# A change to a kernel

A Trainium2 kernel in Tile for eight cores. Each change is traced through the code before it is run; then its result is given, and at the end why.

## The inputs

From the reference program:

~~~python
D_MODEL = 1024
BATCH = 1
SEQ = 1024
DEPTH = 2
N_A = DEPTH // 2
N_B = DEPTH - N_A
HEAD_DIM = 64
MIX_WIDTH = D_MODEL
MEM_LEN = 256
MEM_HEADS = 4
MEM_WIDTH = MEM_HEADS * HEAD_DIM
MAIN_WIDTH = MIX_WIDTH - MEM_WIDTH
POOL_WINDOWS = (2, 4, 8, 16)
POOL_GROUPS = len(POOL_WINDOWS)
POOL_GROUP_DIM = MAIN_WIDTH // POOL_GROUPS
SWA_Q_HEADS = MAIN_WIDTH // HEAD_DIM
SWA_KV_HEADS = 4
SWA_GROUP = SWA_Q_HEADS // SWA_KV_HEADS
KV_WIDTH = 2 * SWA_KV_HEADS * HEAD_DIM
MEM_KV_WIDTH = 2 * MEM_WIDTH
WINDOW = 128
BLOCK = 128
D_FF = 4 * D_MODEL
EPS = 1e-6
kernel_name = "yoco_pool_swa_sink_hybrid"
_drawn_inputs = setup_float32
def setup_float32(seed: int = 0) -> dict:
    key = jax.random.key(0)
    ks = jax.random.split(key, 20)
    f32 = jnp.float32
    def nrm(k, shape, scale):
        return jax.random.normal(k, shape, f32) * scale
    def gain(k, shape):
        return 1.0 + 0.02 * jax.random.normal(k, shape, f32)
    return {
        "x": nrm(ks[0], (BATCH, SEQ, D_MODEL), 1.0),
        "mem": nrm(ks[1], (BATCH, MEM_LEN, D_MODEL), 1.0),
        "norm_mix": gain(ks[2], (DEPTH, D_MODEL)),
        "w_in": nrm(ks[3], (DEPTH, D_MODEL, MIX_WIDTH), D_MODEL ** -0.5),
        "pool_w": nrm(ks[4], (N_A, POOL_GROUPS, POOL_GROUP_DIM, POOL_GROUP_DIM), POOL_GROUP_DIM ** -0.5),
        "pool_scale": gain(ks[5], (N_A, MAIN_WIDTH)),
        "kv_norm": gain(ks[6], (D_MODEL,)),
        "w_kv": nrm(ks[7], (D_MODEL, KV_WIDTH), D_MODEL ** -0.5),
        "k_norm": gain(ks[8], (HEAD_DIM,)),
        "q_norm": gain(ks[9], (N_B, HEAD_DIM)),
        "sinks": nrm(ks[10], (N_B, SWA_Q_HEADS), 0.5),
        "mem_norm": gain(ks[11], (DEPTH, D_MODEL)),
        "w_mem_kv": nrm(ks[12], (DEPTH, D_MODEL, MEM_KV_WIDTH), D_MODEL ** -0.5),
        "mem_q_norm": gain(ks[13], (DEPTH, HEAD_DIM)),
        "mem_k_norm": gain(ks[14], (DEPTH, HEAD_DIM)),
        "w_out": nrm(ks[15], (DEPTH, MIX_WIDTH, D_MODEL), MIX_WIDTH ** -0.5),
        "norm_mlp": gain(ks[16], (DEPTH, D_MODEL)),
        "w_up": nrm(ks[17], (DEPTH, D_MODEL, D_FF), D_MODEL ** -0.5),
        "w_down": nrm(ks[18], (DEPTH, D_FF, D_MODEL), D_FF ** -0.5),
    }
def setup_float32(seed=0):
    import zlib
    import numpy as np
    out = dict(_drawn_inputs(seed))
    spreads = {}
    factors = {'norm_mix': 3.985,
     'pool_scale': 4.198,
     'kv_norm': 8.0,
     'k_norm': 8.0,
     'q_norm': 8.0,
     'sinks': 200.0,
     'mem_norm': 8.0,
     'mem_q_norm': 8.0,
     'mem_k_norm': 8.0,
     'norm_mlp': 2.696}
    for name, (base, spread) in spreads.items():
        noise = np.random.default_rng([zlib.crc32(name.encode()), seed]).standard_normal(out[name].shape)
        drawn = base * np.exp(spread * noise) if base else spread * noise
        out[name] = __import__('jax').numpy.asarray(drawn.astype(out[name].dtype))
    for name, factor in factors.items():
        out[name] = (out[name] * factor).astype(out[name].dtype)
    return out
def setup_inputs():
    return {k: jnp.asarray(v).astype(jnp.bfloat16) for k, v in setup_float32(0).items()}
~~~

## The kernel

This version passes the check below. Parts that the changes do not touch are left out, as marked.

~~~python
from contextlib import ExitStack
from concourse import bass, mybir
from concourse.libnrt import PhysicalAddress
from concourse.replica_groups import get_dma_mask_from_physical, logical_to_physical_core_id
F32 = mybir.dt.float32
F16 = mybir.dt.float16
BF = mybir.dt.bfloat16
ACT = mybir.ActivationFunctionType
OP = mybir.AluOpType
AX = mybir.AxisListType
EPS = 1e-6
NEG = -1.0e30
def input_shard_spec():
    return {
        "w_up": (None, None, "hbm"),
        "w_down": (None, "hbm", None),
        "pool_w": (None, "hbm", None, None),
        "pool_scale": (None, "hbm"),
        "sinks": (None, "hbm"),
    }
def kernel(tc, ins, outs):
    with ExitStack() as es:
        _body(tc, ins, outs, es)
def _body(tc, ins, outs, es):
    nc = tc.nc
    pe, dve, act, gp, sp = nc.tensor, nc.vector, nc.scalar, nc.gpsimd, nc.sync
    out = outs[0]
    cst = es.enter_context(tc.sbuf_pool(name="cst", bufs=1))
    wts = es.enter_context(tc.sbuf_pool(name="wts", bufs=1))
    per = es.enter_context(tc.sbuf_pool(name="per", bufs=1))
    wk = es.enter_context(tc.sbuf_pool(name="wk", bufs=2))
    ps = es.enter_context(tc.psum_pool(name="ps", bufs=2))
    def mm_ps(name):
        return ps.tile([128, 512], F32, name=name, tag="mm", bufs=6)
    def at_ps(name):
        return ps.tile([128, 512], F32, name=name, tag="mm", bufs=6)
    def tr_ps(name):
        return ps.tile([128, 8, 128], F16, name=name, tag="tr", bufs=2)
# ... lines 39 to 41 left out
    recvs = {(k, b, n): per.tile([128, 512], F16, name=f"rc_{k}{b}{n}") for k in "od" for b in (1, 0) for n in (0, 1)}
    kvp = [per.tile([128, 512], F16, name=f"kvp{i}") for i in range(3)]
    gat = [per.tile([128, 3, 1024], BF, name=f"gat{b}") for b in range(2)]
    NX = 21
    slot = [0]
    wi = [wts.tile([128, 8, 384], BF, name="wi0", tag="wi"), None]
    wq = [wts.tile([128, 8, 128], BF, name="wq0", tag="wq"), None]
    wmk = [wts.tile([128, 8, 2, 128], BF, name="wmk0", tag="wmk0"), wts.tile([128, 8, 2, 128], BF, name="wmk1")]
    wo = [wts.tile([128, 4, 1024], BF, name="wo0", tag="wo"), None]
    wb = wts.tile([128, 4, 384], BF, name="wb")
    grow = cst.tile([32, 128], BF, name="grow")
    grow2 = cst.tile([70, 128], BF, name="grow2")
    G_MIX, G_MEM = (0, 8), (16, 24)
    G_MLP, G_KV, G_PS, G_MQ, G_MK, G_Q, G_K = (32, 40), 48, 56, 96, 98, 100, 101
    act.dma_start(out=grow[0:16, :], in_=ins["norm_mix"][:, :].rearrange("l (c p) -> (l c) p", p=128))
    act.dma_start(out=grow[16:32, :], in_=ins["mem_norm"][:, :].rearrange("l (c p) -> (l c) p", p=128))
    xs = [per.tile([128, 1024], BF, name=f"x{b}", tag=f"xk{b}") for b in range(2)]
    xh = per.tile([16, 1024], BF, name="xh", tag="fin0")
    mem_sb = [per.tile([128, 1024], BF, name=f"mem{c}", tag=f"z{c}") for c in range(2)]
    x = ins["x"]
    for c in range(2):
        act.dma_start(out=mem_sb[c][:], in_=ins["mem"][0, 128 * c:128 * c + 128, :])
    for b in (1, 0):
        sp.dma_start(out=xs[b][:], in_=x[0, bass.ds(g_ * 256 + 128 * b, 128), :])
    sp.dma_start(out=xh[:], in_=x[0, bass.ds((g_ * 256 + 1008) % 1024, 16), :])
    ids = cst.tile([128, 8], F32, name="ids")
    gp.iota(ids[:], [[1, 8]], base=0, channel_multiplier=0, allow_small_or_imprecise_dtypes=True)
    par = cst.tile([128, 4, 2], F32, name="par")
    gp.iota(par[:], [[0, 4], [1, 2]], base=0, channel_multiplier=0, allow_small_or_imprecise_dtypes=True)
    idc = cst.tile([128, 2], F32, name="idc")
    eps = cst.tile([128, 1], F32, name="eps")
    gp.memset(eps[:], EPS)
    ident = cst.tile([128, 128], F16, name="ident")
    gp.memset(ident[:], 1.0)
    gp.affine_select(out=ident[:], in_=ident[:], pattern=[[-1, 128]], compare_op=OP.is_equal, fill=0.0,
                     base=0, channel_multiplier=1)
    identb = cst.tile([128, 128], BF, name="identb")
    gp.tensor_copy(out=identb[:], in_=ident[:])
    gp.tensor_copy(out=idc[:, 0:1], in_=ids[:, bass.ds(pid, 1)])
    gp.tensor_copy(out=idc[:, 1:2], in_=par[:].rearrange("p a b -> p (a b)")[:, bass.ds(pid, 1)])
    iot = cst.tile([128, 128], F32, name="iot")
    gp.iota(iot[:], [[1, 128]], base=0, channel_multiplier=-1, allow_small_or_imprecise_dtypes=True)
    tok1 = cst.tile([128, 16], F32, name="tok1")
    gp.iota(tok1[:], [[1, 16]], base=1, channel_multiplier=0, allow_small_or_imprecise_dtypes=True)
    gp.memset(grow2[0:64, :], 0.0)
    gp.memset(wb[:], 0.0)
    act.preload_act_table_set("natural_log_exp_and_others")
    inflight = []
    ahead = [8]
    def load(out_, in_):
        depth = ahead[0]
        d = sp.dma_start(out=out_, in_=in_)
        inflight.append(d)
        if len(inflight) > depth:
            tc.add_manual_dep(d.ins, inflight[-1 - depth].ins.name,
                              mybir.DependencyInfo(mybir.DependencyClass.Sync, mybir.DependencyReason.DATA),
                              reason="bounded queue ahead of the exchanges")
    def load_wi(l):
        v = ins["w_in"][l].rearrange("(c p) n -> p c n", p=128)
        if l == 0:
            load(wi[l][:], v[:, :, bass.ds(t_ * 384, 384)])
        else:
            wi[1] = wts.tile([128, 8, 384], BF, name="wi1", tag="wi")
            wq[1] = wts.tile([128, 8, 128], BF, name="wq1", tag="wq")
            for i in range(3):
                for a in range(2):
                    load(wi[1][:, :, 128 * i + 64 * a:128 * i + 64 * a + 64], v[:, :, bass.ds(t_ * 384 + 192 * a + 64 * i, 64)])
        load(wq[l][:], v[:, :, bass.ds(t_ * 128 + 768, 128)])
    def load_pair_cols(dst, src):
        v = src.rearrange("(c p) n -> p c n", p=128)
        for a in range(2):
            load(dst[:, :, a, :], v[:, :, bass.ds(t_ * 128 + 256 * a, 128)])
    def load_wo(l):
        v = ins["w_out"][l]
        if l == 1:
            wo[1] = wts.tile([128, 4, 1024], BF, name="wo1", tag="wo")
        if l == 0:
            load(wo[l][:, 0:3, :], v[bass.ds(t_ * 384, 384), :].rearrange("(c p) n -> p c n", p=128))
        else:
            for a in range(2):
                load(wo[l][64 * a:64 * a + 64, 0:3, :], v[bass.ds(t_ * 384 + 192 * a, 192), :].rearrange("(c p) n -> p c n", p=64))
        load(wo[l][:, 3, :], v[bass.ds(t_ * 128 + 768, 128), :])
    wu = [[None] * 8, [None] * 8]
    wd = [[None] * 8, [None] * 8]
    def load_up(l):
        v = ins["w_up"][l].rearrange("(c p) n -> p c n", p=128)
        for i in range(8):
            wu[l][i] = wts.tile([128, 8, 256], BF, name=f"wu{l}_{i}", tag=f"wu{i}")
            load(wu[l][i][:], v[:, :, 256 * i:256 * i + 256])
    def load_down(l):
        v = ins["w_down"][l].rearrange("(i c p) n -> i p c n", p=128, c=2)
        for i in range(8):
            wd[l][i] = wts.tile([128, 2, 1024], BF, name=f"wd{l}_{i}", tag=f"wd{i}")
            load(wd[l][i][:], v[i])
    load_wi(0)
    load_pair_cols(wmk[0], ins["w_mem_kv"][0])
    pw = ins["pool_w"][0]
    load(wb[:, 0, 0:192], pw[0, 0:128, :])
    load(wb[0:64, 1, 0:192], pw[0, 128:192, :])
    load(wb[64:128, 2, 192:384], pw[1, 0:64, :])
    load(wb[:, 3, 192:384], pw[1, 64:192, :])
    load_wo(0)
    ahead[0] = 3
    load_up(0)
    load_down(0)
    load_pair_cols(wmk[1], ins["w_mem_kv"][1])
    coll = []
    def xchg(dst, src, step, exp_ns=1500):
        i = slot[0]
        slot[0] += 1
        for arm in tc.SwitchCoreId([mybir.EngineType.Pool], n=128):
            L = arm.logical
# ... lines 154 to 162 left out
    def gather(b, n, src):
        i = slot[0]
        slot[0] += 1
        for arm in tc.SwitchCoreId([mybir.EngineType.Pool], n=128):
            L = arm.logical
# ... lines 168 to 174 left out
            if r == 0:
                tot = sum(get_dma_mask_from_physical(logical_to_physical_core_id(base + q), tgt).bit_count()
                          for q in range(2 + n, 8, 2))
                coll[0].wait_inc(coll[0].sems[i], tot, acquire=[gat[b][:, :, 512 * n:512 * n + 512]], expected_ns=2000)
    gc1 = cst.tile([128, 32], F32, name="gc1")
    gc2 = cst.tile([128, 70], F32, name="gc2")
    kg = cst.tile([128, 3], F32, name="kg")
    def gain_tables():
        dve.tensor_copy(out=grow2[64:70, 64:128], in_=grow2[64:70, 0:64])
        gt2_ps = ps.tile([128, 128], BF, name="gt2_ps", tag="tr", bufs=2)
        pe.transpose(gt2_ps[:, 0:70], grow2[:], identb[0:70, 0:70])
        dve.tensor_copy(out=gc2[:], in_=gt2_ps[:, 0:70])
        dve.scalar_tensor_tensor(out=kg[:, 0:2], in0=gcol(G_MQ, 2), scalar=0.125, in1=gcol(G_MK, 2),
                                 op0=OP.mult, op1=OP.mult)
        dve.scalar_tensor_tensor(out=kg[:, 2:3], in0=gcol(G_Q, 1), scalar=0.125, in1=gcol(G_K, 1),
                                 op0=OP.mult, op1=OP.mult)
    def gcol(base, cnt):
        return gc1[:, base:base + cnt] if base < 32 else gc2[:, base - 32:base - 32 + cnt]
    def gb(base, n=128, cnt=8):
        return gcol(base, cnt).unsqueeze(2).to_broadcast([128, cnt, n])
    def small(name, n=1):
        return wk.tile([128, n], F32, name=name, tag=name, bufs=4)
    uid = [0]
    def keep(n=1):
        uid[0] += 1
        return cst.tile([128, n], F32, name=f"k{uid[0]}")
    class Stats:
        def __init__(self, n=128):
            self.n, self.ss, self.t = n, keep(2), {}
        def half(self, src, i):
            n = self.n
            junk = wk.tile([128, 512], BF, name="junk", tag="junk", bufs=1)
            act.activation(out=junk[0:n, :], in_=src[:, 512 * i:512 * i + 512], func=ACT.Square, scale=1.0 / 32,
                           accum_out=self.ss[0:n, i:i + 1])
        def close(self):
            n = self.n
            ms, ln = self.t["ms"], self.t["ln"] = keep(), keep()
            dve.tensor_tensor(out=ms[0:n, :], in0=self.ss[0:n, 0:1], in1=self.ss[0:n, 1:2], op=OP.add)
            act.activation(out=ln[0:n, :], in_=ms[0:n, :], func=ACT.Ln, bias=eps[0:n, :])
        def need(self, *keys):
            n, ln = self.n, self.t["ln"]
            for key in keys:
                t = self.t[key] = keep()
                if key == "rs":
                    act.activation(out=t[0:n, :], in_=ln[0:n, :], func=ACT.Exp, scale=-0.5)
                elif key == "rs2":
                    act.activation(out=t[0:n, :], in_=ln[0:n, :], func=ACT.Exp, scale=-1.0)
                elif key == "nhl":
                    dve.tensor_scalar(out=t[0:n, :], in0=ln[0:n, :], scalar1=-0.5, scalar2=None, op0=OP.mult)
                elif key == "dg":
                    et = small("et")
                    dve.tensor_scalar(out=et[:], in0=self.t["ms"][:], scalar1=EPS, scalar2=EPS, op0=OP.add, op1=OP.mult)
                    t = self.t[key] = wk.tile([128, 128], BF, name="dg", tag="dg", bufs=3)
                    dve.tensor_scalar(out=t[:], in0=ident[:], scalar1=et[:], scalar2=None, op0=OP.mult)
        def __getitem__(self, key):
            return self.t[key][0:self.n, :]
    class Transposer:
        def __init__(self, src, n, idn):
            self.src, self.n, self.idn, self.tp = src, n, idn, [None, None]
        def pe(self, hf):
            n = self.n
            tp = self.tp[hf] = ps.tile([128, 4, 128], self.src.dtype, name="tp", tag="tr", bufs=2)
            for c in range(4):
                k = 4 * hf + c
                pe.transpose(tp[:, c, 0:n], self.src[0:n, 128 * k:128 * k + 128], self.idn[0:n, 0:n])
        def evac(self, hf, dst, g0):
            dve.tensor_tensor(out=dst[:, 4 * hf:4 * hf + 4, :], in0=self.tp[hf][:, :, 0:self.n],
                              in1=gb(g0 + 4 * hf, self.n, 4), op=OP.mult)
    def proj_T(dst_ps, wfn, xT, tsl):
        for c in range(8):
            pe.matmul(dst_ps, wfn(c), xT[:, c, tsl], start=(c == 0), stop=(c == 7))
    class KeyNorm:
        def __init__(self, kps, sts, col, dst):
            self.kps, self.sts, self.col, self.dst, self.n = kps, sts, col, dst, 128 * len(sts)
        def square(self):
            self.sq = wk.tile([128, 256], BF, name="ksq", tag="ksq")
            act.activation(out=self.sq[:, 0:self.n], in_=self.kps, func=ACT.Square)
        def mean(self):
            self.mp = mm_ps("ms_ps")
            for i, st in enumerate(self.sts):
                sl = slice(128 * i, 128 * i + 128)
                pe.matmul(self.mp[:, sl], bdo[:], self.sq[:, sl], start=True, stop=False)
                pe.matmul(self.mp[:, sl], onesb[:], st.t["dg"][:], start=False, stop=True)
        def rsqrt(self):
            n = self.n
            self.rk = wk.tile([128, 256], F32, name="rk", tag="rk")
            act.activation(out=self.rk[:, 0:n], in_=self.mp[:, 0:n], func=ACT.Ln)
            act.activation(out=self.rk[:, 0:n], in_=self.rk[:, 0:n], func=ACT.Exp, scale=-0.5)
        def apply(self):
            for a in range(2):
                pr = slice(64 * a, 64 * a + 64)
                dve.scalar_tensor_tensor(out=self.dst[pr, a, :], in0=self.kps[pr], scalar=kg[pr, self.col:self.col + 1],
                                         in1=self.rk[pr, 0:self.n], op0=OP.mult, op1=OP.mult)
    def halves(ap):
        return ap.rearrange("p (x y) -> p x y", y=64)[:, ::3, :]
    class Queries:
        def __init__(self, nt, st):
            self.nt, self.st, self.qps = nt, st, mm_ps("q_ps")
        def proj(self, i, wfn, xT):
            proj_T(self.qps[:, 128 * i:128 * i + 128], wfn, xT, slice(0, 128))
        def evac(self):
            n = 128 * self.nt
            self.qT = wk.tile([128, 512], F16, name="qT", tag="qT", bufs=3)
            act.copy(out=self.qT[:, 0:n], in_=self.qps[:, 0:n])
            self.sq = wk.tile([128, 512], BF, name="qsq", tag="qsq")
            dve.tensor_tensor(out=self.sq[:, 0:n], in0=self.qps[:, 0:n], in1=self.qT[:, 0:n], op=OP.mult)
        def mean(self):
            self.sp = mm_ps("st_ps")
            for i in range(self.nt):
                pe.matmul(self.sp[:, 2 * i:2 * i + 2], self.sq[:, 128 * i:128 * i + 128], hones[:], start=True, stop=True)
        def rsqrt(self):
            n = 2 * self.nt
            self.rq = keep(8)
            act.activation(out=self.rq[:, 0:n], in_=self.sp[:, 0:n], func=ACT.Ln, scale=self.st["rs2"], bias=eps[:])
            act.activation(out=self.rq[:, 0:n], in_=self.rq[:, 0:n], func=ACT.Exp, scale=-0.5, bias=self.st["nhl"])
    class Unit:
        def finish_p(self):
            dve.reciprocal(out=self.sm[:], in_=self.sm[:])
            for a in range(2):
                dve.tensor_scalar(out=self.e[:, a, 0:256], in0=self.e[:, a, 0:256], scalar1=self.sm[:, a:a + 1],
                                  scalar2=None, op0=OP.mult)
        def turn(self):
            self.tp = ps.tile([128, 4, 128], F16, name="ptp", tag="tr", bufs=2)
            for a in range(2):
                for c in range(2):
                    pe.transpose(self.tp[:, 2 * a + c, :], self.e[:, a, 128 * c:128 * c + 128], ident[:])
        def turn_evac(self):
            self.pT = wk.tile([128, 4, 128], F16, name="pT", tag="pT", bufs=3)
            act.copy(out=self.pT[:], in_=self.tp[:])
        def pv(self):
            self.o = mm_ps("o_ps")
            for k in range(4):
                a, c = k // 2, k % 2
                pe.matmul(self.o[:, 0:128], self.values(c, a), self.pT[:, k, :], start=(k == 0), stop=(k == 3))
        def out(self):
            dve.tensor_copy(out=self.dst, in_=self.o[:, 0:128])
    class MemUnit(Unit):
        def __init__(self, l, q, tile_, dst):
            self.l, self.q, self.t, self.dst = l, q, tile_, dst
        def values(self, c, a):
            return mvp[self.l][:, c, 128 * a:128 * a + 128]
        def scores(self):
            self.s = mm_ps("s_ps")
            pe.matmul(self.s[:], self.q.qT[:, 128 * self.t:128 * self.t + 128],
                      mkp[self.l][:].rearrange("p a m -> p (a m)"), start=True, stop=True)
        def logits(self):
            self.s3 = self.s[:].rearrange("p (a m) -> p a m", a=2)
            mx = small("mmx", 2)
            dve.tensor_reduce(out=mx[:], in_=self.s3, axis=AX.X, op=OP.max)
            self.nb = small("mnb", 2)
            dve.scalar_tensor_tensor(out=self.nb[:], in0=mx[:], scalar=-1.0, in1=self.q.rq[:, 2 * self.t:2 * self.t + 2],
                                     op0=OP.mult, op1=OP.mult)
        def exps(self):
            self.e = wk.tile([128, 2, 260], F16, name="se", tag="se", bufs=3)
            self.sm = small("ssm", 2)
            for a in range(2):
                h_ = 2 * self.t + a
                act.activation(out=self.e[:, a, 0:256], in_=self.s3[:, a, :], func=ACT.Exp, scale=self.q.rq[:, h_:h_ + 1],
                               bias=self.nb[:, a:a + 1], accum_out=self.sm[:, a:a + 1])
    sbt = [per.tile([128, 2, 260], F32, name=f"sbt{i}") for i in range(3)]
    class SwaUnit(Unit):
        def __init__(self, b, i, q, dst):
            self.b, self.i, self.q, self.dst = b, i, q, dst
        def values(self, c, a):
            return kvp[self.b + c][:, 256 + 128 * a:384 + 128 * a]
        def scores(self):
            self.s = mm_ps("s_ps")
            for k in (1, 0) if self.b == 1 else (0, 1):
                pe.matmul(self.s[:, 256 * k:256 * k + 256], self.q.qT[:, 128 * self.i:128 * self.i + 128],
                          kvp[self.b + k][:, 0:256], start=True, stop=True)
        def logits(self):
            s4 = self.s[:].rearrange("p (k a m) -> p a k m", k=2, a=2)
            sb = sbt[self.i]
            for a in range(2):
                h_ = 2 * self.i + a
                dve.scalar_tensor_tensor(out=sb[:, a, 0:256].rearrange("p (k m) -> p k m", k=2), in0=s4[:, a],
                                         scalar=self.q.rq[:, h_:h_ + 1], in1=bias[:, h_], op0=OP.mult, op1=OP.add)
            self.ng = small("sng", 2)
            dve.tensor_reduce(out=self.ng[:], in_=sb[:, :, 0:257], axis=AX.X, op=OP.max, negate=True)
        def exps(self):
            sb = sbt[self.i]
            self.e = wk.tile([128, 2, 260], F16, name="se", tag="se", bufs=3)
            self.sm = small("ssm", 2)
            for a in range(2):
                act.activation(out=self.e[:, a, 0:257], in_=sb[:, a, 0:257], func=ACT.Exp, bias=self.ng[:, a:a + 1],
                               accum_out=self.sm[:, a:a + 1])
    h = [per.tile([128, 1024], F32, name=f"h{b}") for b in range(2)]
    h16 = [per.tile([128, 1024], F16, name=f"hh{b}") for b in range(2)]
    zT = [per.tile([128, 16, 128], BF, name=f"zT{b}", tag=f"z{b}") for b in range(2)]
    xT_ = [per.tile([128, 8, 128], F16, name=f"xTa{b}") for b in range(2)]
    xK_ = [per.tile([128, 8, 128], F16, name=f"xTk{b}", tag=f"xk{b}") for b in range(2)]
    aT_ = [per.tile([128, 4, 128], F16, name=f"aT{b}") for b in range(2)]
    HS = (slice(0, 512), slice(512, 1024))
    def partial_steps(b, nk, lfn, rfn, key, base, exp_ns, scale=None, per_step=2):
        part = wk.tile([128, 1024], F16, name="part", tag="part")
# ... lines 370 to 384 left out
    def sum16(b, key, n):
        dve.tensor_tensor(out=h16[b][:, HS[n]], in0=h[b][:, HS[n]], in1=recvs[key, b, n][:], op=OP.add)
    def sum32(b, key, n):
        gp.tensor_tensor(out=h[b][:, HS[n]], in0=h[b][:, HS[n]], in1=recvs[key, b, n][:], op=OP.add)
    def out_steps(l, b, base, per_step=2):
        return partial_steps(b, 4, lambda k: aT_[b][:, k, :], lambda k, n: wo[l][:, k, 512 * n:512 * n + 512], "o", base,
                             (3000, 1500)[l], per_step=per_step)
    mst = {}
    def mlp_in_steps(l, b):
        st, tr = Stats(), Transposer(h16[b], 128, ident)
        def second():
            sum16(b, "o", 1)
            tr.pe(1)
            tr.evac(1, xT_[b], G_MLP[l])
            st.half(h16[b], 1)
        def last():
            for n in range(2):
                sum32(b, "o", n)
            st.close()
            st.need("rs2")
            mst[b] = st
        def first():
            sum16(b, "o", 0)
            tr.pe(0)
            tr.evac(0, xT_[b], G_MLP[l])
            st.half(h16[b], 0)
        return [first, second, last]
    def up_steps(l, b):
        z = [None]
        def step(i, m):
            if m == 0:
                z[0] = mm_ps("z_ps")
            for c in range(8):
                pe.matmul(z[0][:, 128 * m:128 * m + 128], wu[l][2 * i + m // 2][:, c, 128 * (m % 2):128 * (m % 2) + 128],
                          xT_[b][:, c, :], start=(c == 0), stop=(c == 7))
            if m == 3:
                zr = wk.tile([128, 512], F32, name="zr", tag="zr")
                act.activation(out=zr[:], in_=z[0][:], func=ACT.Relu)
                dve.tensor_tensor(out=zT[b][:, 4 * i:4 * i + 4, :].rearrange("p m t -> p (m t)"),
                                  in0=zr[:], in1=z[0][:], op=OP.mult)
        return [lambda i=i, m=m: step(i, m) for i in range(4) for m in range(4)]
    def down_steps(l, b):
        return partial_steps(b, 16, lambda k: zT[b][:, k, :],
                             lambda k, n: wd[l][k // 2][:, k % 2, 512 * n:512 * n + 512], "d", h[b], (2500, 1500)[l],
                             scale=lambda: mst[b]["rs2"])
    def run(steps):
        for f in steps:
            f()
    def weave(main, *fills):
        left = [list(f) for _, _, f in fills]
        for i, f in enumerate(main):
            f()
            for (at, every, _), q in zip(fills, left):
                if q and i >= at and (i - at) % every == 0:
                    q.pop(0)()
        for q in left:
            run(q)
    hones = cst.tile([128, 2], BF, name="hones")
# ... lines 443 to 445 left out
    bdo = cst.tile([128, 128], BF, name="bdo")
# ... lines 447 to 449 left out
    onesb = cst.tile([128, 128], BF, name="onesb")
    gp.memset(onesb[:], 1.0)
    mkp = [per.tile([128, 2, 256], F16, name=f"mkp{l}") for l in range(2)]
    mvp = [per.tile([128, 2, 256], F16, name=f"mvp{l}") for l in range(2)]
    for z in (mkp[0], mvp[0]):
        gp.memset(z[:], 0.0)
    memT = [per.tile([128, 8, 256], F16, name=f"memT{l}", tag=f"mT{l}") for l in range(2)]
    mem_st = [Stats(), Stats()]
    xst = [Stats(), Stats()]
    sth = Stats(16)
    xhT = per.tile([128, 8, 16], F16, name="xhT")
    u = [per.tile([128, 384], F16, name=f"u{b}") for b in range(2)]
    uh = per.tile([16, 384], F16, name="uh")
    q0 = {}
    bias = cst.tile([128, 6, 2, 128], F32, name="bias")
    def mem_T(l, c):
        tr = Transposer(mem_sb[c], 128, identb)
        for hf in range(2):
            tr.pe(hf)
            tr.evac(hf, memT[l][:, :, 128 * c:128 * c + 128], G_MEM[l])
    def mem_kv_steps(l):
        kn = [None]
        def k():
            kp = mm_ps("mk_ps")
            proj_T(kp[:, 0:256], lambda c: wmk[l][:, c, 0, :], memT[l], slice(0, 256))
            kn[0] = KeyNorm(kp[:, 0:256], mem_st, l, mkp[l])
            kn[0].square()
        def v(mc):
            vp = mm_ps("mv_ps")
            for c in range(8):
                pe.matmul(vp[:, 0:128], memT[l][:, c, 128 * mc:128 * mc + 128], wmk[l][:, c, 1, :],
                          start=(c == 0), stop=(c == 7))
            act.activation(out=halves(mvp[l][:, mc, :]), in_=vp[:, 0:128].rearrange("p (a y) -> p a y", a=2),
                           func=ACT.Copy, scale=mem_st[mc]["rs"])
        def r():
            kn[0].mean()
            kn[0].rsqrt()
        return [k, lambda: v(0), r, lambda: v(1), lambda: kn[0].apply()]
    def x_T(src, n, st, dst):
        tr = Transposer(src, n, identb)
        for hf in range(2):
            tr.pe(hf)
            tr.evac(hf, dst, G_MIX[0])
            st.half(src, hf)
    def in_proj0(dst, xT, n, st):
        up = mm_ps("u_ps")
        for c in range(8):
            pe.matmul(up[0:n, 0:384], xT[:, c, :], wi[0][:, c, :], start=(c == 0), stop=(c == 7))
        act.activation(out=dst[:], in_=up[0:n, 0:384], func=ACT.Copy, scale=st["rs"])
    dT_, mx_ = {}, {}
    def pool_d(b):
        d = mm_ps("d_ps")
        own = (pow0, pow1)[b]
        spec = ((0, 0, 0, 1), (128, 1, 0, 2), (384, 2, 1, 1))
        for col, ck, j0, nj in spec:
            dst = d[:, col:col + 128 * nj]
            pe.matmul(dst, u[b][:, 128 * ck:128 * ck + 128],
                      own[:, j0:j0 + nj, :].rearrange("p j t -> p (j t)"), start=True, stop=False)
            if b == 1:
                pe.matmul(dst, u[0][:, 128 * ck:128 * ck + 128],
                          ppr1[:, j0:j0 + nj, :].rearrange("p j t -> p (j t)"), start=False, stop=True)
            else:
                pe.matmul(dst, uh[:, 128 * ck:128 * ck + 128],
                          ppr0[:, j0:j0 + nj, :].rearrange("p j t -> p (j t)"), start=False, stop=True)
        dT_[b] = wk.tile([128, 4, 128], F16, name="dT", tag="dT")
        act.copy(out=dT_[b][:].rearrange("p s t -> p (s t)"), in_=d[:])
    def pool_mx(b):
        mx, dT = mm_ps("mx_ps"), dT_[b]
        for oc, ks in enumerate(((0, 1), (0, 1, 2, 3), (2, 3))):
            for i, k in enumerate(ks):
                pe.matmul(mx[:, 128 * oc:128 * oc + 128], wb[:, k, 128 * oc:128 * oc + 128], dT[:, k, :],
                          start=(i == 0), stop=(i == len(ks) - 1))
        dve.tensor_tensor(out=aT_[b][:, 0:3, :], in0=mx[:, 0:384].rearrange("p (c t) -> p c t", c=3),
                          in1=gb(G_PS, 128, 3), op=OP.mult)
    def build_bias():
        btmp = wk.tile([128, 512], F32, name="btmp", tag="zr")
        dist = btmp[:, 0:256].rearrange("p (k m) -> p k m", k=2)
        gp.iota(dist, [[-128, 2], [-1, 128]], base=128, channel_multiplier=1, allow_small_or_imprecise_dtypes=True)
        mask = btmp[:, 256:512].rearrange("p (k m) -> p k m", k=2)
        m2 = bias[:, 0]
        dve.tensor_scalar(out=mask, in0=dist, scalar1=0.0, scalar2=NEG, op0=OP.is_lt, op1=OP.mult)
        dve.tensor_scalar(out=m2, in0=dist, scalar1=128.0, scalar2=NEG, op0=OP.is_ge, op1=OP.mult)
        dve.tensor_tensor(out=mask, in0=mask, in1=m2, op=OP.add)
        dve.tensor_scalar(out=dist, in0=dist, scalar1=sfac[:], scalar2=None, op0=OP.mult)
        for i in range(3):
            for a in range(2):
                sl = 2.0 ** (-8.0 * (i + 3 * a + 1) / 12.0)
                h = 2 * i + a
                dve.scalar_tensor_tensor(out=bias[:, h], in0=dist, scalar=sl, in1=mask, op0=OP.mult, op1=OP.add)
    for z in gat:
        gp.memset(z[:], 0.0)
    gp.dma_start(out=grow2[64:66, 0:64], in_=ins["mem_q_norm"][:, :])
    gp.dma_start(out=grow2[66:68, 0:64], in_=ins["mem_k_norm"][:, :])
    gp.dma_start(out=grow2[68:69, 0:64], in_=ins["q_norm"][:, :])
    gp.dma_start(out=grow2[69:70, 0:64], in_=ins["k_norm"][:].rearrange("(a c) -> a c", a=1))
    gp.dma_start(out=grow2[24:27, :], in_=ins["pool_scale"][0].rearrange("(c p) -> c p", p=128))
    gp.dma_start(out=grow2[0:16, :], in_=ins["norm_mlp"][:, :].rearrange("l (c p) -> (l c) p", p=128))
    gp.dma_start(out=grow2[16:24, :], in_=ins["kv_norm"][:].rearrange("(c p) -> c p", p=128))
    sink_raw = cst.tile([128, 6], BF, name="sink_raw")
    gp.dma_start(out=sink_raw[:], in_=ins["sinks"][0:1, :].to_broadcast([128, 6]))
    idf = cst.tile([128, 1], F32, name="idf")
    tf = cst.tile([128, 1], F32, name="tf")
    ng0 = cst.tile([128, 1], F32, name="ng0")
    fm = cst.tile([128, 1], F32, name="fm")
    sfac = cst.tile([128, 1], F32, name="sfac")
    wj = cst.tile([128, 2], F32, name="wj")
    wm = cst.tile([128, 4], F32, name="wm")
    rwj = cst.tile([128, 2], F32, name="rwj")
    rz = cst.tile([128, 2], F32, name="rz")
    tmp2 = cst.tile([128, 48], F32, name="tmp2")
    band_t = wk.tile([128, 384], F32, name="band_t", tag="zr")
    dio, ge0 = iot[:], band_t[:, 0:128]
    bands = (band_t[:, 128:256], band_t[:, 256:384])
    cnt = tmp2[:, 0:32].rearrange("p (j t) -> p j t", j=2)
    pow1 = cst.tile([128, 2, 128], F16, name="pow1")
    pow0 = cst.tile([128, 2, 128], F16, name="pow0")
    ppr1 = cst.tile([128, 2, 128], F16, name="ppr1")
    ppr0 = cst.tile([16, 2, 128], F16, name="ppr0")
    def core_consts():
        dve.tensor_copy(out=idf[:], in_=idc[:, 0:1])
        dve.tensor_copy(out=tf[:], in_=idc[:, 1:2])
        dve.tensor_scalar(out=ng0[:], in0=idf[:], scalar1=2.0, scalar2=None, op0=OP.is_ge)
        dve.tensor_scalar(out=fm[:], in0=ng0[:], scalar1=-NEG, scalar2=NEG, op0=OP.mult, op1=OP.add)
        dve.tensor_scalar(out=sfac[:], in0=tf[:], scalar1=15.0 / 16, scalar2=-1.0, op0=OP.mult, op1=OP.add)
        for j in range(2):
            dve.tensor_scalar(out=wj[:, j:j + 1], in0=tf[:], scalar1=6.0 * (j + 1), scalar2=2.0 * (j + 1),
                              op0=OP.mult, op1=OP.add)
        dve.tensor_scalar(out=wm[:, 0:2], in0=wj[:], scalar1=-128.0, scalar2=None, op0=OP.add)
        dve.tensor_scalar(out=wm[:, 2:4], in0=wj[:], scalar1=-16.0, scalar2=None, op0=OP.add)
        dve.reciprocal(out=rwj[:], in_=wj[:])
        dve.tensor_scalar(out=rz[:], in0=rwj[:], scalar1=ng0[:], scalar2=None, op0=OP.mult)
    def band_consts():
        dve.tensor_scalar(out=ge0, in0=dio, scalar1=0.0, scalar2=None, op0=OP.is_ge)
        for j in range(2):
            w1, band = wj[:, j:j + 1], bands[j]
            dve.scalar_tensor_tensor(out=band, in0=dio, scalar=w1, in1=ge0, op0=OP.is_lt, op1=OP.mult)
            dve.scalar_tensor_tensor(out=pow1[:, j, :], in0=band, scalar=rwj[:, j:j + 1], in1=ident[:],
                                     op0=OP.mult, op1=OP.subtract)
            dve.tensor_scalar(out=ppr1[:, j, :], in0=dio, scalar1=wm[:, j:j + 1], scalar2=rwj[:, j:j + 1],
                              op0=OP.is_lt, op1=OP.mult)
            dve.tensor_scalar(out=ppr0[:, j, :], in0=dio[0:16], scalar1=wm[0:16, 2 + j:3 + j],
                              scalar2=rz[0:16, j:j + 1], op0=OP.is_lt, op1=OP.mult)
            dve.tensor_scalar(out=cnt[:, j], in0=tok1[:], scalar1=w1, scalar2=w1, op0=OP.min, op1=OP.subtract)
            dve.scalar_tensor_tensor(out=cnt[:, j], in0=cnt[:, j], scalar=ng0[:], in1=cnt[:, j],
                                     op0=OP.mult, op1=OP.subtract)
            dve.tensor_scalar(out=cnt[:, j], in0=cnt[:, j], scalar1=-1.0, scalar2=w1, op0=OP.mult, op1=OP.add)
            dve.tensor_copy(out=pow0[:, j, 16:128], in_=pow1[:, j, 16:128])
        dve.reciprocal(out=cnt, in_=cnt)
        for j in range(2):
            dve.tensor_tensor(out=cnt[:, j], in0=cnt[:, j], in1=bands[j][:, 0:16], op=OP.mult)
            dve.tensor_tensor(out=pow0[:, j, 0:16], in0=cnt[:, j], in1=ident[:, 0:16], op=OP.subtract)
    coll.append(es.enter_context(tc.collective(
        replica_groups=[list(range(8))], shared_outs=[*[r[:] for r in recvs.values()], kvp[0][:], *[q[:] for q in gat]],
        sems=NX)))
    es.enter_context(tc.manual_schedule(engines={mybir.EngineType.PE, mybir.EngineType.DVE, mybir.EngineType.Activation}))
    gt_ps = ps.tile([128, 128], BF, name="gt_ps", tag="tr", bufs=2)
    pe.transpose(gt_ps[:, 0:32], grow[:], identb[0:32, 0:32])
    core_consts()
    dve.tensor_copy(out=gc1[:], in_=gt_ps[:, 0:32])
    for b in (1, 0):
        x_T(xs[b], 128, xst[b], xT_[b])
        xst[b].close()
        xst[b].need("rs", "rs2", "nhl")
        if b == 1:
            band_consts()
    x_T(xh, 16, sth, xhT)
    sth.close()
    sth.need("rs")
    for c in range(2):
        mem_T(0, c)
        mem_st[c].half(mem_sb[c], 0)
        mem_st[c].half(mem_sb[c], 1)
        mem_st[c].close()
        mem_st[c].need("rs", "dg")
        in_proj0(u[1 - c], xT_[1 - c], 128, xst[1 - c])
    in_proj0(uh, xhT, 16, sth)
    gain_tables()
    for b in (1, 0):
        q0[b] = Queries(1, xst[b])
        q0[b].proj(0, lambda c: wq[0][:, c, :], xT_[b])
        q0[b].evac()
    pool_d(1)
    mk = mem_kv_steps(0)
    mk[0]()
    for b in (1, 0):
        q0[b].mean()
        q0[b].rsqrt()
    mk[2]()
    mk[4]()
    pool_d(0)
    m0 = {b: MemUnit(0, q0[b], 0, aT_[b][:, 3, :]) for b in (1, 0)}
    m0[1].scores()
    m0[0].scores()
    m0[1].logits()
    m0[1].exps()
    pool_mx(1)
    mk[1]()
    m0[0].logits()
    m0[0].exps()
    mk[3]()
    pool_mx(0)
    op = {b: out_steps(0, b, xs[b], 3) for b in (1, 0)}
    m0[1].finish_p()
    m0[1].turn()
    m0[1].turn_evac()
    op[1][0]()
    op[1][2]()
    m0[0].finish_p()
    m0[0].turn()
    m0[0].turn_evac()
    m0[1].pv()
    m0[1].out()
    op[0][0]()
    op[0][2]()
    op[1][1]()
    op[1][3]()
    m0[0].pv()
    m0[0].out()
    op[0][1]()
    op[0][3]()
    for c in range(2):
        mem_T(1, c)
    run(mlp_in_steps(0, 1))
    weave(up_steps(0, 1), (5, 2, mlp_in_steps(0, 0)))
    def late_consts():
        for z in (mkp[1], mvp[1], kvp[1], kvp[2]):
            dve.memset(z[:], 0.0)
        for i in range(3):
            dve.tensor_copy(out=sbt[i][:, :, 256], in_=sink_raw[:].rearrange("p (a i) -> p i a", a=2)[:, i])
    weave(up_steps(0, 0), (1, 2, [late_consts, *mem_kv_steps(1), build_bias]))
    wkv = wts.tile([128, 8, 2, 128], BF, name="wkv", tag="wmk0")
    load_pair_cols(wkv, ins["w_kv"])
    load_wi(1)
    load_wo(1)
    load_up(1)
    run(down_steps(0, 1))
    st1, q1 = [Stats(), Stats()], {}
    def front_steps(b):
        st, tr = st1[b], Transposer(h16[b], 128, ident)
        s = {}
        dst = kvp[b + 1]
        def first():
            sum16(b, "d", 0)
            tr.pe(0)
            tr.evac(0, xK_[b], G_KV)
            tr.evac(0, xT_[b], G_MIX[1])
            st.half(h16[b], 0)
# ... lines 697 to 719 left out
        def apply():
            s["kn"].apply()
            if b == 1:
                xchg(kvp[0][:], dst[:], lambda r: (r + 2) % 8, 3000)
        def q(i):
            if i == 0:
                q1[b] = Queries(4, st)
            j = (3, 0, 1, 2)[i]
            q1[b].proj(j, (lambda c: wi[1][:, c, 128 * j:128 * j + 128]) if j < 3 else (lambda c: wq[1][:, c, :]), xT_[b])
        def qe():
            q1[b].evac()
        def qm():
            q1[b].mean()
            q1[b].rsqrt()
# ... lines 734 to 786 left out
    fin = [per.tile([128, 1024], BF, name=f"fin{b}", tag=f"mT{b}") for b in range(2)]
    def final(b, n):
        dve.tensor_tensor(out=fin[b][:, HS[n]], in0=h[b][:, HS[n]], in1=recvs["d", b, n][:], op=OP.add)
        gather(b, n, fin[b])
    def store(b):
        sp.dma_start(out=out[0, 128 * b:128 * b + 128, :], in_=fin[b][:])
        sp.dma_start(out=out[0, 256:1024, :].rearrange("(g b p) d -> b p g d", b=2, p=128)[b], in_=gat[b][:])
# ... lines 794 to 801 left out
~~~

## The check

Each version is built for the chip and then run in the instruction-level simulator with its race detector on. The run must end, and the outputs must be finite and agree with the reference within bounds. A version can fail by a data race, a semaphore race, a deadlock, NaN or inf, wrong values, a read of memory that it has not written, or a refusal by the build. The simulator fills memory that was never written with NaN and refuses most reads of bytes that still belong to an earlier tile. Tile gives a tile its slot at its first write; tiles of one tag take their slots in the order in which the code first writes them, while other ready work may be reordered; a deadlock over slots is found when the kernel is built.

## Change 1, to the kernel above

~~~diff
--- before.py
+++ after.py
@@ -57,7 +57,7 @@
     act.dma_start(out=grow[16:32, :], in_=ins["mem_norm"][:, :].rearrange("l (c p) -> (l c) p", p=128))
     xs = [per.tile([128, 1024], BF, name=f"x{b}", tag=f"xk{b}") for b in range(2)]
     xh = per.tile([16, 1024], BF, name="xh", tag="fin0")
-    mem_sb = [per.tile([128, 1024], BF, name=f"mem{c}", tag=f"z{c}") for c in range(2)]
+    mem_sb = [per.tile([128, 1024], BF, name=f"mem{c}", tag=f"sb{c}") for c in range(2)]
     x = ins["x"]
     for c in range(2):
         act.dma_start(out=mem_sb[c][:], in_=ins["mem"][0, 128 * c:128 * c + 128, :])
@@ -84,10 +84,19 @@
     tok1 = cst.tile([128, 16], F32, name="tok1")
     gp.iota(tok1[:], [[1, 16]], base=1, channel_multiplier=0, allow_small_or_imprecise_dtypes=True)
     gp.memset(grow2[0:64, :], 0.0)
+    gp.dma_start(out=grow2[64:66, 0:64], in_=ins["mem_q_norm"][:, :])
+    gp.dma_start(out=grow2[66:68, 0:64], in_=ins["mem_k_norm"][:, :])
+    gp.dma_start(out=grow2[68:69, 0:64], in_=ins["q_norm"][:, :])
+    gp.dma_start(out=grow2[69:70, 0:64], in_=ins["k_norm"][:].rearrange("(a c) -> a c", a=1))
+    gp.dma_start(out=grow2[24:27, :], in_=ins["pool_scale"][0].rearrange("(c p) -> c p", p=128))
+    gp.dma_start(out=grow2[0:16, :], in_=ins["norm_mlp"][:, :].rearrange("l (c p) -> (l c) p", p=128))
+    gp.dma_start(out=grow2[16:24, :], in_=ins["kv_norm"][:].rearrange("(c p) -> c p", p=128))
+    sink_raw = cst.tile([128, 6], BF, name="sink_raw")
+    gp.dma_start(out=sink_raw[:], in_=ins["sinks"][0:1, :].to_broadcast([128, 6]))
     gp.memset(wb[:], 0.0)
     act.preload_act_table_set("natural_log_exp_and_others")
     inflight = []
-    ahead = [8]
+    ahead = [4]
     def load(out_, in_):
         depth = ahead[0]
         d = sp.dma_start(out=out_, in_=in_)
@@ -133,8 +142,8 @@
         for i in range(8):
             wd[l][i] = wts.tile([128, 2, 1024], BF, name=f"wd{l}_{i}", tag=f"wd{i}")
             load(wd[l][i][:], v[i])
+    load_pair_cols(wmk[0], ins["w_mem_kv"][0])
     load_wi(0)
-    load_pair_cols(wmk[0], ins["w_mem_kv"][0])
     pw = ins["pool_w"][0]
     load(wb[:, 0, 0:192], pw[0, 0:128, :])
     load(wb[0:64, 1, 0:192], pw[0, 128:192, :])
@@ -206,10 +215,17 @@
             junk = wk.tile([128, 512], BF, name="junk", tag="junk", bufs=1)
             act.activation(out=junk[0:n, :], in_=src[:, 512 * i:512 * i + 512], func=ACT.Square, scale=1.0 / 32,
                            accum_out=self.ss[0:n, i:i + 1])
-        def close(self):
+        def full(self, src):
+            n = self.n
+            junk = wk.tile([128, 1024], BF, name="junkf", tag="part", bufs=2)
+            act.activation(out=junk[0:n, :], in_=src[:], func=ACT.Square, scale=1.0 / 32, accum_out=self.ss[0:n, 0:1])
+        def close(self, whole=False):
             n = self.n
             ms, ln = self.t["ms"], self.t["ln"] = keep(), keep()
-            dve.tensor_tensor(out=ms[0:n, :], in0=self.ss[0:n, 0:1], in1=self.ss[0:n, 1:2], op=OP.add)
+            if whole:
+                self.t["ms"] = ms = self.ss[:, 0:1]
+            else:
+                dve.tensor_tensor(out=ms[0:n, :], in0=self.ss[0:n, 0:1], in1=self.ss[0:n, 1:2], op=OP.add)
             act.activation(out=ln[0:n, :], in_=ms[0:n, :], func=ACT.Ln, bias=eps[0:n, :])
         def need(self, *keys):
             n, ln = self.n, self.t["ln"]
@@ -331,7 +347,7 @@
                 h_ = 2 * self.t + a
                 act.activation(out=self.e[:, a, 0:256], in_=self.s3[:, a, :], func=ACT.Exp, scale=self.q.rq[:, h_:h_ + 1],
                                bias=self.nb[:, a:a + 1], accum_out=self.sm[:, a:a + 1])
-    sbt = [per.tile([128, 2, 260], F32, name=f"sbt{i}") for i in range(3)]
+    sbt = [per.tile([128, 2, 260], F32, name=f"sbt{i}", tag=f"sb{i}") for i in range(3)]
     class SwaUnit(Unit):
         def __init__(self, b, i, q, dst):
             self.b, self.i, self.q, self.dst = b, i, q, dst
@@ -490,7 +506,6 @@
         for hf in range(2):
             tr.pe(hf)
             tr.evac(hf, dst, G_MIX[0])
-            st.half(src, hf)
     def in_proj0(dst, xT, n, st):
         up = mm_ps("u_ps")
         for c in range(8):
@@ -536,17 +551,6 @@
                 sl = 2.0 ** (-8.0 * (i + 3 * a + 1) / 12.0)
                 h = 2 * i + a
                 dve.scalar_tensor_tensor(out=bias[:, h], in0=dist, scalar=sl, in1=mask, op0=OP.mult, op1=OP.add)
-    for z in gat:
-        gp.memset(z[:], 0.0)
-    gp.dma_start(out=grow2[64:66, 0:64], in_=ins["mem_q_norm"][:, :])
-    gp.dma_start(out=grow2[66:68, 0:64], in_=ins["mem_k_norm"][:, :])
-    gp.dma_start(out=grow2[68:69, 0:64], in_=ins["q_norm"][:, :])
-    gp.dma_start(out=grow2[69:70, 0:64], in_=ins["k_norm"][:].rearrange("(a c) -> a c", a=1))
-    gp.dma_start(out=grow2[24:27, :], in_=ins["pool_scale"][0].rearrange("(c p) -> c p", p=128))
-    gp.dma_start(out=grow2[0:16, :], in_=ins["norm_mlp"][:, :].rearrange("l (c p) -> (l c) p", p=128))
-    gp.dma_start(out=grow2[16:24, :], in_=ins["kv_norm"][:].rearrange("(c p) -> c p", p=128))
-    sink_raw = cst.tile([128, 6], BF, name="sink_raw")
-    gp.dma_start(out=sink_raw[:], in_=ins["sinks"][0:1, :].to_broadcast([128, 6]))
     idf = cst.tile([128, 1], F32, name="idf")
     tf = cst.tile([128, 1], F32, name="tf")
     ng0 = cst.tile([128, 1], F32, name="ng0")
@@ -557,120 +561,118 @@
     rwj = cst.tile([128, 2], F32, name="rwj")
     rz = cst.tile([128, 2], F32, name="rz")
     tmp2 = cst.tile([128, 48], F32, name="tmp2")
-    band_t = wk.tile([128, 384], F32, name="band_t", tag="zr")
-    dio, ge0 = iot[:], band_t[:, 0:128]
-    bands = (band_t[:, 128:256], band_t[:, 256:384])
+    band_t = wk.tile([128, 256], F32, name="band_t", tag="zr")
+    dio = iot[:]
+    iot2 = wk.tile([128, 128], F32, name="iot2", tag="zr")
+    bands = (band_t[:, 0:128], band_t[:, 128:256])
+    fz = cst.tile([128, 1], F32, name="fz")
     cnt = tmp2[:, 0:32].rearrange("p (j t) -> p j t", j=2)
     pow1 = cst.tile([128, 2, 128], F16, name="pow1")
     pow0 = cst.tile([128, 2, 128], F16, name="pow0")
     ppr1 = cst.tile([128, 2, 128], F16, name="ppr1")
     ppr0 = cst.tile([16, 2, 128], F16, name="ppr0")
-    def core_consts():
-        dve.tensor_copy(out=idf[:], in_=idc[:, 0:1])
-        dve.tensor_copy(out=tf[:], in_=idc[:, 1:2])
-        dve.tensor_scalar(out=ng0[:], in0=idf[:], scalar1=2.0, scalar2=None, op0=OP.is_ge)
-        dve.tensor_scalar(out=fm[:], in0=ng0[:], scalar1=-NEG, scalar2=NEG, op0=OP.mult, op1=OP.add)
-        dve.tensor_scalar(out=sfac[:], in0=tf[:], scalar1=15.0 / 16, scalar2=-1.0, op0=OP.mult, op1=OP.add)
+    dve.tensor_copy(out=idf[:], in_=idc[:, 0:1])
+    dve.tensor_copy(out=tf[:], in_=idc[:, 1:2])
+    dve.tensor_scalar(out=ng0[:], in0=idf[:], scalar1=2.0, scalar2=None, op0=OP.is_ge)
+    dve.tensor_scalar(out=fz[:], in0=ng0[:], scalar1=-1.0, scalar2=1.0, op0=OP.mult, op1=OP.add)
+    dve.tensor_scalar(out=fm[:], in0=ng0[:], scalar1=-NEG, scalar2=NEG, op0=OP.mult, op1=OP.add)
+    dve.tensor_scalar(out=sfac[:], in0=tf[:], scalar1=15.0 / 16, scalar2=-1.0, op0=OP.mult, op1=OP.add)
+    for j in range(2):
+        dve.tensor_scalar(out=wj[:, j:j + 1], in0=tf[:], scalar1=6.0 * (j + 1), scalar2=2.0 * (j + 1),
+                          op0=OP.mult, op1=OP.add)
+    dve.tensor_scalar(out=wm[:, 0:2], in0=wj[:], scalar1=-128.0, scalar2=None, op0=OP.add)
+    dve.tensor_scalar(out=wm[:, 2:4], in0=wj[:], scalar1=-16.0, scalar2=None, op0=OP.add)
+    dve.reciprocal(out=rwj[:], in_=wj[:])
+    dve.tensor_scalar(out=rz[:], in0=rwj[:], scalar1=ng0[:], scalar2=None, op0=OP.mult)
+    ge0 = iot2
+    gp.tensor_scalar(out=ge0[:], in0=dio, scalar1=0.0, scalar2=None, op0=OP.is_ge)
+    for j in range(2):
+        w1 = wj[:, j:j + 1]
+        gp.tensor_scalar(out=ppr1[:, j, :], in0=dio, scalar1=wm[:, j:j + 1], scalar2=rwj[:, j:j + 1],
+                         op0=OP.is_lt, op1=OP.mult)
+        gp.tensor_scalar(out=ppr0[:, j, :], in0=dio[0:16], scalar1=wm[0:16, 2 + j:3 + j],
+                         scalar2=rz[0:16, j:j + 1], op0=OP.is_lt, op1=OP.mult)
+        gp.tensor_scalar(out=cnt[:, j], in0=tok1[:], scalar1=w1, scalar2=w1, op0=OP.min, op1=OP.subtract)
+        gp.tensor_scalar(out=cnt[:, j], in0=cnt[:, j], scalar1=fz[:], scalar2=w1, op0=OP.mult, op1=OP.add)
+    def band_consts():
         for j in range(2):
-            dve.tensor_scalar(out=wj[:, j:j + 1], in0=tf[:], scalar1=6.0 * (j + 1), scalar2=2.0 * (j + 1),
-                              op0=OP.mult, op1=OP.add)
-        dve.tensor_scalar(out=wm[:, 0:2], in0=wj[:], scalar1=-128.0, scalar2=None, op0=OP.add)
-        dve.tensor_scalar(out=wm[:, 2:4], in0=wj[:], scalar1=-16.0, scalar2=None, op0=OP.add)
-        dve.reciprocal(out=rwj[:], in_=wj[:])
-        dve.tensor_scalar(out=rz[:], in0=rwj[:], scalar1=ng0[:], scalar2=None, op0=OP.mult)
-    def band_consts():
-        dve.tensor_scalar(out=ge0, in0=dio, scalar1=0.0, scalar2=None, op0=OP.is_ge)
-        for j in range(2):
-            w1, band = wj[:, j:j + 1], bands[j]
-            dve.scalar_tensor_tensor(out=band, in0=dio, scalar=w1, in1=ge0, op0=OP.is_lt, op1=OP.mult)
-            dve.scalar_tensor_tensor(out=pow1[:, j, :], in0=band, scalar=rwj[:, j:j + 1], in1=ident[:],
+            dve.scalar_tensor_tensor(out=bands[j], in0=dio, scalar=wj[:, j:j + 1], in1=ge0[:], op0=OP.is_lt, op1=OP.mult)
+            dve.scalar_tensor_tensor(out=pow1[:, j, :], in0=bands[j], scalar=rwj[:, j:j + 1], in1=ident[:],
                                      op0=OP.mult, op1=OP.subtract)
-            dve.tensor_scalar(out=ppr1[:, j, :], in0=dio, scalar1=wm[:, j:j + 1], scalar2=rwj[:, j:j + 1],
-                              op0=OP.is_lt, op1=OP.mult)
-            dve.tensor_scalar(out=ppr0[:, j, :], in0=dio[0:16], scalar1=wm[0:16, 2 + j:3 + j],
-                              scalar2=rz[0:16, j:j + 1], op0=OP.is_lt, op1=OP.mult)
-            dve.tensor_scalar(out=cnt[:, j], in0=tok1[:], scalar1=w1, scalar2=w1, op0=OP.min, op1=OP.subtract)
-            dve.scalar_tensor_tensor(out=cnt[:, j], in0=cnt[:, j], scalar=ng0[:], in1=cnt[:, j],
-                                     op0=OP.mult, op1=OP.subtract)
-            dve.tensor_scalar(out=cnt[:, j], in0=cnt[:, j], scalar1=-1.0, scalar2=w1, op0=OP.mult, op1=OP.add)
-            dve.tensor_copy(out=pow0[:, j, 16:128], in_=pow1[:, j, 16:128])
+    def band_edge():
         dve.reciprocal(out=cnt, in_=cnt)
+        dve.tensor_copy(out=pow0[:, :, 16:128], in_=pow1[:, :, 16:128])
         for j in range(2):
             dve.tensor_tensor(out=cnt[:, j], in0=cnt[:, j], in1=bands[j][:, 0:16], op=OP.mult)
             dve.tensor_tensor(out=pow0[:, j, 0:16], in0=cnt[:, j], in1=ident[:, 0:16], op=OP.subtract)
+    for z in gat:
+        gp.memset(z[:], 0.0)
     coll.append(es.enter_context(tc.collective(
         replica_groups=[list(range(8))], shared_outs=[*[r[:] for r in recvs.values()], kvp[0][:], *[q[:] for q in gat]],
         sems=NX)))
     es.enter_context(tc.manual_schedule(engines={mybir.EngineType.PE, mybir.EngineType.DVE, mybir.EngineType.Activation}))
     gt_ps = ps.tile([128, 128], BF, name="gt_ps", tag="tr", bufs=2)
     pe.transpose(gt_ps[:, 0:32], grow[:], identb[0:32, 0:32])
-    core_consts()
     dve.tensor_copy(out=gc1[:], in_=gt_ps[:, 0:32])
-    for b in (1, 0):
-        x_T(xs[b], 128, xst[b], xT_[b])
-        xst[b].close()
-        xst[b].need("rs", "rs2", "nhl")
-        if b == 1:
-            band_consts()
-    x_T(xh, 16, sth, xhT)
-    sth.close()
-    sth.need("rs")
     for c in range(2):
         mem_T(0, c)
-        mem_st[c].half(mem_sb[c], 0)
-        mem_st[c].half(mem_sb[c], 1)
-        mem_st[c].close()
+        x_T(xs[1 - c], 128, xst[1 - c], xT_[1 - c])
+    for c in range(2):
+        mem_st[c].full(mem_sb[c])
+        mem_st[c].close(True)
         mem_st[c].need("rs", "dg")
-        in_proj0(u[1 - c], xT_[1 - c], 128, xst[1 - c])
-    in_proj0(uh, xhT, 16, sth)
+        xst[1 - c].full(xs[1 - c])
+        xst[1 - c].close(True)
+        xst[1 - c].need("rs", "rs2", "nhl")
+    x_T(xh, 16, sth, xhT)
+    sth.full(xh)
+    sth.close(True)
+    sth.need("rs")
     gain_tables()
+    mk = mem_kv_steps(0)
+    mk[0]()
+    mk[1]()
+    mk[2]()
+    mk[3]()
+    band_consts()
+    mk[4]()
+    in_proj0(u[1], xT_[1], 128, xst[1])
+    in_proj0(u[0], xT_[0], 128, xst[0])
     for b in (1, 0):
         q0[b] = Queries(1, xst[b])
         q0[b].proj(0, lambda c: wq[0][:, c, :], xT_[b])
         q0[b].evac()
-    pool_d(1)
-    mk = mem_kv_steps(0)
-    mk[0]()
+    m0 = {b: MemUnit(0, q0[b], 0, aT_[b][:, 3, :]) for b in (1, 0)}
+    in_proj0(uh, xhT, 16, sth)
     for b in (1, 0):
         q0[b].mean()
         q0[b].rsqrt()
-    mk[2]()
-    mk[4]()
-    pool_d(0)
-    m0 = {b: MemUnit(0, q0[b], 0, aT_[b][:, 3, :]) for b in (1, 0)}
+    band_edge()
     m0[1].scores()
     m0[0].scores()
     m0[1].logits()
     m0[1].exps()
-    pool_mx(1)
-    mk[1]()
+    pool_d(1)
     m0[0].logits()
+    pool_d(0)
     m0[0].exps()
-    mk[3]()
-    pool_mx(0)
-    op = {b: out_steps(0, b, xs[b], 3) for b in (1, 0)}
     m0[1].finish_p()
     m0[1].turn()
     m0[1].turn_evac()
-    op[1][0]()
-    op[1][2]()
+    pool_mx(1)
     m0[0].finish_p()
+    m0[1].pv()
+    m0[1].out()
     m0[0].turn()
     m0[0].turn_evac()
-    m0[1].pv()
-    m0[1].out()
-    op[0][0]()
-    op[0][2]()
-    op[1][1]()
-    op[1][3]()
+    pool_mx(0)
+    op = {b: out_steps(0, b, xs[b], 4) for b in (1, 0)}
+    run(op[1])
     m0[0].pv()
     m0[0].out()
-    op[0][1]()
-    op[0][3]()
-    for c in range(2):
-        mem_T(1, c)
+    run(op[0])
     run(mlp_in_steps(0, 1))
-    weave(up_steps(0, 1), (5, 2, mlp_in_steps(0, 0)))
+    weave(up_steps(0, 1), (3, 2, mlp_in_steps(0, 0)), (9, 2, [lambda c=c: mem_T(1, c) for c in range(2)]))
     def late_consts():
         for z in (mkp[1], mvp[1], kvp[1], kvp[2]):
             dve.memset(z[:], 0.0)
~~~

### Trace

1. The diff, hunk by hunk.
 - `mem_sb` moves from tags `z0/z1` to `sb0/sb1`.
 - The `grow2` and `sink_raw` DMAs move up. `ahead` goes from 8 to 4.
 - The `wmk[0]` load now precedes `load_wi(0)`.
 - `Stats.full` (junk in tag `part`) and `close(whole)` are new.
 - `sbt` takes tags `sb0..sb2`. `x_T` loses `st.half`.
 - The `gat` memsets move below the constants.
 - Core constants become inline DVE code. `ge0` (tile `iot2`, tag `zr`), `ppr1`, `ppr0` and `cnt` go to GpSimd. `fz` and `band_edge` are new.
 - The prologue is reordered, `per_step` goes from 3 to 4, and `mem_T(1,c)` moves into a weave.

2. Tag `sb`. Does `sbt` take the slot while `mem_sb` is still needed? `mem_sb[c]` is read by `mem_T(0,c)`, by `mem_st[c].full`, and last by `mem_T(1,c)`, woven at trips 9 and 11 of `up_steps(0,1)`. The first `sbt` write is `dve.tensor_copy(out=sbt[i][:, :, 256]` in `late_consts`, in the next weave. First writes therefore come mem, then sbt, and every mem reader precedes the second. Sizes are 2048 and 2080 bytes, so the slot does not grow.
 The move is also needed: `zT[1]` is first written at trip 3 (`m == 3`), before trip 9. With the old `z1` tag that write would have waited on a later PE read, while here the tag belongs to `zT` alone.

3. `grow2` rows. `gp.memset(grow2[0:64, :], 0.0)` stands before the moved DMAs, which write rows 64-69, 24-26, 0-15 and 16-23. Rows 27-63 keep zero. Columns 64:128 of rows 64-69 are written in `gain_tables` before the transpose. All 70 rows are filled, and Tile orders memset against DMA. `sink_raw` is defined before `late_consts` reads it.

4. Loads. With depth 4, load 5 waits for load 1, and so on; each dependency points backwards only. `wb` is still memset in code before its loads, and `wmk[0]` is a first writer of its tag. No wait points forward.

5. `Stats.full`. One Square over 1024 columns with scale 1/32 accumulates sum(x²)/1024 in `ss[:, 0:1]`, the value the two halves summed to. Is the unwritten `ss[:, 1:2]` read? `close(True)` replaces `ms` with `self.ss[:, 0:1]`, and the add reading column 1 sits in the `else`. `close()` without the flag still follows two `half` calls in `mlp_in_steps`. For `sth`, n is 16: `full` writes rows 0-15, and Ln reads `ms[0:n, :]`, the same rows. `dg` reads 128 rows, but only for `mem_st`, whose n is 128.
 The extra `keep()` for `ms` is never written or read in this path, so no unwritten bytes are consumed. `junkf` is 1024 × 2 bytes, as `part` is; five of them rotate over two slots, all written by ACT alone.

6. Removed `st.half` in `x_T`: its callers are xs[1], xs[0] and xh. Each gets a `full` before its `close(True)`, and `need` then supplies `rs`, `rs2`, `nhl`, or `rs` alone for `sth`. `Queries.rsqrt` uses `rs2` and `nhl`, both present.

7. Constants. Old count: c = min(tok,w) − w, then c·ng0 − c, then times −1 plus w, which is c(1 − ng0) + w. New: c·`fz` + w with `fz` = 1 − ng0. For a core with ng0 = 1 both give w; with ng0 = 0 both give min(tok,w). `ge0`, `ppr1` and `ppr0` have unchanged formulas.
 Are the operands legal for GpSimd? All are in SBUF with [P,1] fp32 scalars; none is in PSUM, which that engine cannot reach. The Trainium skill does not say outright that comparison `tensor_scalar` runs on it; this remains a small build risk.
 The two `cnt` instructions read and write the same partitions, so under the GPSIMD page's ownership of 16 partitions per core each core reads its own output; Tile tracks the dependency as well.

8. Tag `zr`, two slots. First writes are `iot2` (GpSimd), then `band_t` (`bands[0]` on DVE), then `zr` in `up_steps`. `iot2` dies after `band_consts`, `band_t` after `band_edge`, both ahead of the first `zr`. DVE waits for `ge0`; GpSimd waits for `wm`, `rwj` and `fz`, which stand earlier on DVE and need only `idc` and `iot`-era work. Is there a cycle? No: each edge runs backwards in the code.
 `band_edge` needs `pow1` and `bands`, written earlier, and `pool_d(0)`, which reads `pow0`, comes after it.

9. `gat` memsets still precede `tc.collective`, which lists `gat` in `shared_outs`. No remote arrival can be placed before them on the printed lines.

10. Prologue and PSUM: `mm` has six slots. In order: kp, v0, mp, v1, u1, u0, q1, q0, uh, two `st_ps`, s1, s0, d1, d0, mx1, o1, mx0. The seventh, q1, needs kp's slot or another. `kp` is released by `mk[4]()`, whose `rk` needs `mean` and ACT work, all issued before q1. At `pool_d(0)` the live set can include s1, s0, d1 and d0. ACT order is exps(1), dT1, dT0, exps(0), and none waits on a later PE matmul. Tag `tr` has each transpose followed by its evacuation on DVE or ACT, so two slots suffice.

11. Reads before writes in the new order. `memT[0]` is filled before `mk[0]`, `kg` in `gain_tables` before `mk[4]`, and `gc2` before `pool_mx`. `u[1]`, `u[0]` and `uh` precede `pool_d`. `mk[1]` and `mk[3]` fill `mvp[0]` before `pv`. `out` for block 1 fills `aT_[1][:,3,:]` before `run(op[1])`, and `m0[0].out()` precedes `run(op[0])`.

12. `per_step` 4: `partial_steps` is partly left out. The call passes nk = 4, and `run` executes every returned step, in block order 1, 0, as the final steps ran before. Exchange numbering thus appears unchanged, but the hidden body is not judged.

13. Weave: `mlp_in_steps(0,0)` runs at trips 3, 5 and 7. Its `sum16` waits on exchanges from op[0], already issued on every core, so no circular wait across cores arises. `memT[1]` is complete before `mem_kv_steps(1)`.

14. Weighing. The riskiest new access is `sbt` over `mem_sb`, closed by `mem_T(1,c)` at trips 9 and 11 ahead of `late_consts`. Remaining doubt lies in the GpSimd comparison instructions and the unseen `partial_steps`. The forecast is a pass.

Verdict before the run: it passes the check (chance of passing: 85 in 100).

### Result

The version passed the check.

## Why change 1 passed

A near version deadlocked:

~~~text
concourse.bass_interp.DeadlockException: Deadlock detected!
Tile zT1_234 (needed by I-1764, InstTensorTensor from kernel.py::439) is waiting for a slot of tag 'z1' of pool 'per' (bufs=1); all of that tag's slots are held by mem1_143.
Tile wu1_0_2143 (needed by I-2144, InstDMACopy from kernel.py::102) is waiting for a slot of tag 'wu0' of pool 'wts' (bufs=1); all of that tag's slots are held by wu0_0_189.
Tile wu1_1_2145 (needed by I-2146, InstDMACopy from kernel.py::102) is waiting for a slot of tag 'wu1' of pool 'wts' (bufs=1); all of that tag's slots are held by wu0_1_191.
[cut]
~~~

From that version to this one:

~~~diff
--- before.py
+++ after.py
@@ -58,5 +58,5 @@
     xs = [per.tile([128, 1024], BF, name=f"x{b}", tag=f"xk{b}") for b in range(2)]
     xh = per.tile([16, 1024], BF, name="xh", tag="fin0")
-    mem_sb = [per.tile([128, 1024], BF, name=f"mem{c}", tag=f"z{c}") for c in range(2)]
+    mem_sb = [per.tile([128, 1024], BF, name=f"mem{c}", tag=f"sb{c}") for c in range(2)]
     x = ins["x"]
     for c in range(2):
@@ -348,5 +348,5 @@
                 act.activation(out=self.e[:, a, 0:256], in_=self.s3[:, a, :], func=ACT.Exp, scale=self.q.rq[:, h_:h_ + 1],
                                bias=self.nb[:, a:a + 1], accum_out=self.sm[:, a:a + 1])
-    sbt = [per.tile([128, 2, 260], F32, name=f"sbt{i}") for i in range(3)]
+    sbt = [per.tile([128, 2, 260], F32, name=f"sbt{i}", tag=f"sb{i}") for i in range(3)]
     class SwaUnit(Unit):
         def __init__(self, b, i, q, dst):
~~~

The easiest break was the slot of `mem_sb[1]`. The change moves `mem_T(1, c)` into `weave(up_steps(0, 1), ...)` with start 9 and stride 2, so the last reads of `mem_sb[0]` and `mem_sb[1]` come after main steps 9 and 11. `up_steps(0, 1)` first writes `zT[1]` at step 3.

The near version kept `tag=f"z{c}"`. Its message names the pair: `zT1_234` waits for tag `z1`, held by `mem1_143`. DVE is under `manual_schedule`, so the `mem_T(1, c)` evacuations stand behind that blocked write. PE is under `manual_schedule` too: after step 3 it comes to the transposes of `mlp_in_steps(0, 0)`, which read the `h16[0]` that `sum16` writes on DVE behind the same write, so the `mem1` transposes, later in PE's order, do not run and `mem1` is not released. The `wu` lines are likely consequences: `wu0` tiles keep readers in the unfinished up steps. `z0` is not named in the lines printed, which fits: `zT[0]` is first written in the later `up_steps(0, 0)`.

Here `tag=f"sb{c}"` pairs `mem_sb` with `sbt`, first written in `late_consts`, run in the weave after the last `mem_T`. The deciding rule, from the task's text and the message: a tile's first write waits for the earlier holder's last reader, so that reader must not stand behind the write. Before the change, `mem_T(1, c)` ran ahead of `run(mlp_in_steps(0, 1))`, which protected tag `z`.

The trace in hindsight. Two details are wrong, without effect on the verdict. Step 5 says that `dg` is read only for `mem_st`, but `front_steps` also applies a `KeyNorm`, whose `mean` reads a `dg`; the `Stats` it uses is in left-out lines, and those of `st1` have n = 128 too. Step 7 gives all the GpSimd instructions [P,1] scalars, but `ge0` takes the immediate `0.0`. Step 2 decided it: it placed the first `zT[1]` write at trip 3, the `mem_T(1, c)` reads at 9 and 11, and `late_consts` after both, and it saw that the old tag would make the write wait on a later read. Recounts agree: 2048 and 2080 bytes; five `full` calls; q1 as the seventh `mm` tile; `cnt` as c(1 − ng0) + w. Steps 12 and 13 rest on the left-out `partial_steps` and `xchg`. The pass settles step 7's doubt about comparisons on GpSimd for the build and simulator only; on the chip it is not run.

To carry over. When reads of a tile are moved later among engines under a manual schedule, check whether the next tile of its tag is now first written before those reads; if so, check that the new tag's next owner is first written after them.
